# A change to a kernel

A Trainium2 kernel in raw Bass. Each change is traced through the code before it is run; then its result is given, and at the end why.

## The inputs

From the reference program:

~~~python
D_MODEL = 1024
BATCH = 1
SEQ = 2048
DEPTH = 2
MIX_WIDTH = D_MODEL
POOL_WINDOWS = (2, 4, 8, 16)
POOL_WIDTH = MIX_WIDTH // 2
POOL_GROUP = POOL_WIDTH // len(POOL_WINDOWS)
HGRN_WIDTH = MIX_WIDTH - POOL_WIDTH
HGRN_EXPAND = 128
HGRN_HEADS = HGRN_WIDTH // HGRN_EXPAND
HGRN_HEAD_I = HGRN_WIDTH // HGRN_HEADS
HGRN_FDIM = HGRN_HEADS * HGRN_EXPAND
HGRN_CHUNK = 64
EVEN_IN = POOL_WIDTH + 2 * HGRN_FDIM + HGRN_WIDTH + MIX_WIDTH
RWKV_HEAD = 64
RWKV_HEADS = MIX_WIDTH // RWKV_HEAD
DECAY_LORA = 64
ICL_LORA = 64
VALUE_LORA = 32
N_EVEN = (DEPTH + 1) // 2
N_ODD = DEPTH // 2
NORM_EPS = 1e-6
LNX_EPS = 64e-5
F32 = jnp.float32
kernel_name = "hybrid_pool_hgrn2_rwkv7_adaln"
_drawn_inputs = setup_inputs
def setup_inputs(seed: int = 0) -> dict:
    key = jax.random.key(seed)
    ks = iter(jax.random.split(key, 32))
    def nrm(shape, scale):
        return scale * jax.random.normal(next(ks), shape, F32)
    D, W = D_MODEL, MIX_WIDTH
    return {
        "x": nrm((BATCH, SEQ, D), 1.0),
        "c": nrm((BATCH, D), 1.0),
        "ada_w": nrm((DEPTH, D, 3 * D), D ** -0.5),
        "ada_b": nrm((DEPTH, 3 * D), 0.01),
        "pre_g": 1.0 + nrm((DEPTH, D), 0.05),
        "post_g": 1.0 + nrm((DEPTH, D), 0.05),
        "ev_w_in": nrm((N_EVEN, D, EVEN_IN), D ** -0.5),
        "ev_w_out": nrm((N_EVEN, W, D), W ** -0.5),
        "pool_w": nrm((N_EVEN, len(POOL_WINDOWS), POOL_GROUP, POOL_GROUP), POOL_GROUP ** -0.5),
        "pool_scale": 1.0 + nrm((N_EVEN, POOL_WIDTH), 0.1),
        "hgrn_lb_logits": nrm((N_EVEN, HGRN_FDIM), 0.5),
        "hgrn_onorm_g": 1.0 + nrm((N_EVEN, HGRN_WIDTH), 0.05),
        "rw_mu": jax.random.uniform(next(ks), (N_ODD, 6, D), F32),
        "rw_w_rkvz": nrm((N_ODD, 4, D, W), D ** -0.5),
        "rw_w0": jax.random.uniform(next(ks), (N_ODD, W), F32, -5.0, 0.0),
        "rw_w1": nrm((N_ODD, D, DECAY_LORA), D ** -0.5),
        "rw_w2": nrm((N_ODD, DECAY_LORA, W), 0.1 * DECAY_LORA ** -0.5),
        "rw_a0": nrm((N_ODD, W), 0.1),
        "rw_a1": nrm((N_ODD, D, ICL_LORA), D ** -0.5),
        "rw_a2": nrm((N_ODD, ICL_LORA, W), 0.1 * ICL_LORA ** -0.5),
        "rw_k_k": 0.85 + nrm((N_ODD, W), 0.05),
        "rw_k_a": 1.0 + nrm((N_ODD, W), 0.05),
        "rw_r_k": nrm((N_ODD, RWKV_HEADS, RWKV_HEAD), 0.1),
        "rw_lnx_g": 1.0 + nrm((N_ODD, W), 0.05),
        "rw_lnx_b": nrm((N_ODD, W), 0.01),
        "rw_w_out": nrm((N_ODD, W, D), W ** -0.5),
        "rw_v0": nrm((N_ODD - 1, W), 0.1),
        "rw_v1": nrm((N_ODD - 1, D, VALUE_LORA), D ** -0.5),
        "rw_v2": nrm((N_ODD - 1, VALUE_LORA, W), 0.1 * VALUE_LORA ** -0.5),
    }
def setup_inputs(seed=0):
    import zlib
    import numpy as np
    out = dict(_drawn_inputs(seed))
    spreads = {}
    factors = {'ada_b': 2.941,
     'rw_w1': 7.691,
     'rw_w2': 8.0,
     'rw_a0': 2.972,
     'rw_lnx_g': 3.032,
     'rw_lnx_b': 8.0}
    for name, (base, spread) in spreads.items():
        noise = np.random.default_rng([zlib.crc32(name.encode()), seed]).standard_normal(out[name].shape)
        drawn = base * np.exp(spread * noise) if base else spread * noise
        out[name] = jnp.asarray(drawn.astype(out[name].dtype))
    for name, factor in factors.items():
        out[name] = (out[name] * factor).astype(out[name].dtype)
    return out
~~~

## The kernel

This version passes the check below. Parts that the changes do not touch are left out, as marked.

~~~python
from contextlib import ExitStack
import concourse.bass as bass
import concourse.mybir as mybir
from concourse.alu_op_type import AluOpType as ALU
ACT = mybir.ActivationFunctionType
F32 = mybir.dt.float32
I32 = mybir.dt.int32
U8 = mybir.dt.uint8
ds = bass.ds
P = 128
D = 1024
KC = D // P
SEQ = 2048
TB = 512
JT = TB // P
HG = 4
RP = 8
NP = 6
HC = 128
LEVELS = 7
RC = 64
NCH = TB // RC
RN = 2 + 4 * KC
RN_CHAIN = 2 + 2 * KC + 2
GROUPS = [(0, 1), (2,), (3,)]
EARLY_K = [[0, 1, 2, 4, 5, 6], [0, 1, 2, 3, 4, 5, 6]]
EVAC_AT = [[0, 1], [], [], [2], [], [], [3], []]
SLOTS = 8
DECAY = 0.6065306597126334
EPS = 1e-6
LNX_EPS = 64e-5
SS_SCALE = 1e6
HALF_LN_SS = 6.907755278982137
CLAMP = 1e19
ROWS_A = {"ada_b": 0, "pre_g": 48, "c": 64, "pool_scale": 72, "onorm": 76, "lb": 80}
N_A = 84
ROWS_B = {"w0": 0, "a0": 8, "k_k": 16, "k_a": 24, "r_k": 32, "lnx_g": 40, "lnx_b": 48, "mu": 56}
N_B = 104
MU_R, MU_K, MU_V, MU_Z, MU_W, MU_A = range(6)
PROJ_F, PROJ_Q, PROJ_I, PROJ_U, PROJ_GP, PROJ_GH = range(NP)
HP_AT_LEVEL = [12, 14, 17, 20, 23, 26, 29, 32]
HP_AT_POOL, HP_AT_KEYS, HP_AT_CHAIN = 36, 38, 40
PROJ_GROUP = [2, 1, 3, 0, 4, 5]
LORA_SLOT = 7
USES = [(HG if s < NP else 0) + 1 + (1 if s == LORA_SLOT else 0) + 4 + 1 for s in range(SLOTS)]
def use_hgrn(b, g, s):
    return b * USES[s] + g
def use_out0(b, s):
    return b * USES[s] + (HG if s < NP else 0)
def use_lora(b):
    return b * USES[LORA_SLOT] + 1
def use_rwkv(b, pp, s):
    return b * USES[s] + (HG if s < NP else 0) + 1 + (1 if s == LORA_SLOT else 0) + pp
def use_out1(b, s):
    return use_rwkv(b, 4, s)
class Own:
    def __init__(self, eng, sem):
        self.eng, self.sem, self.n = eng, sem, 0
    def __call__(self, ins):
        ins.then_inc(self.sem, 1)
        self.n += 1
        return self.n
    def wait(self, n=None):
        self.eng.wait_ge(self.sem, self.n if n is None else n)
    def restart(self):
        if self.n:
            self.wait()
            self.eng.sem_clear(self.sem)
            self.n = 0
def build(nc, io, n_blocks=SEQ // TB):
    ctx = ExitStack()
    with ctx:
        def sb(name, shape, dt=F32):
            return ctx.enter_context(nc.sbuf_tensor(name, shape, dt))
        bank = [ctx.enter_context(nc.psum_tensor(f"bank{i}", [P, 512], F32)) for i in range(8)]
        MS, XB, UZ, YB = bank[4], bank[5], bank[6], bank[7]
        OB = bank[5]
        LV = [bank[6], bank[7]]
        arena = sb("arena", [P, 4096 + 4104 + 8900])
        xres = arena[:, 0:4096].rearrange("p (j d) -> p j d", j=JT)
        hT = arena[:, 4096:8200].rearrange("p (k t) -> p k t", k=KC)
        xm = sb("xm", [P, 4 * KC * TB])
# ... lines 83 to 86 left out
        reset64 = sb("reset64", [P, TB])
        reset128 = sb("reset128", [P, TB])
        gmask = sb("gmask", [P, 128])
        wmask = sb("wmask", [P, 6, 128])
        lmask = sb("lmask", [P, 8, 128], U8)
        ident = sb("ident", [P, 128])
        ones = sb("ones", [P, 128])
        blk = sb("blk", [P, 128])
        blk64 = sb("blk64", [P, 128])
        PA = sb("PA", [P, N_A])
        PB = sb("PB", [P, N_B])
# ... lines 98 to 111 left out
        Mcur = sb("Mcur", [P, 64])
# ... lines 113 to 118 left out
        def hview(n):
            a = xm[:, pos[0]:pos[0] + n]
            pos[0] += n
            return a
# ... lines 123 to 131 left out
        XN = 4096
        XP = 12288
        XS = 8192
        xmv = [xm[:, i * KC * TB:(i + 1) * KC * TB].rearrange("p (k t) -> p k t", k=KC) for i in range(4)]
        rpos = [0]
        def rview(n):
            a = arena[:, rpos[0]:rpos[0] + n]
            rpos[0] += n
            return a
        r_AR, r_BK = rview(1024), rview(1024)
        r_BKt, r_UV = rview(1024), rview(1024)
        r_Gs = rview(2048)
        r_N, r_L, r_T, r_TT = rview(1024), rview(1024), rview(1024), rview(1024)
        r_sw, r_cs, r_pv, r_av, r_k, r_v, r_r, r_z, r_ta, r_tb, r_km, r_kn, r_bv = (rview(TB) for _ in range(13))
        r_pm = rview(64)
        r_xs = rview(64)
        r_ec = rview(NCH)
        r_y, r_yd = r_L[:, 0:TB], r_L[:, TB:2 * TB]
        r_zs = r_TT[:, 0:TB]
        assert rpos[0] <= 4096 + 4104 + 8900, rpos[0]
        resid = nc.dram_tensor("residual_scratch", [n_blocks, P, JT * D], F32, kind="Internal").ap()
        ada_w = [xm[:, i * 3072:(i + 1) * 3072] for i in range(4)]
        ada_acc = [wring[:, 3 * i:3 * i + 3, :].rearrange("p s n -> p (s n)") for i in range(2)]
        rowsA = wring[:, 3, 0:128]
        rowsB = wring[:, 3, 128:256]
        m_s, m_t, m_x, m_y = (wring[:, 4, i * 128:(i + 1) * 128] for i in range(4))
        i_s, i_t, i_x, i_y = (wring[:, 5, i * 128:(i + 1) * 128].bitcast(I32) for i in range(4))
# ... lines 159 to 161 left out
        m_ge = wring[:, 4, 512:640]
        m_le = wring[:, 4, 640:768]
        names = """su_rows su_post su_iota su_tr su_param su_csig su_cond su_lbe su_acc su_accd su_mm
        su_done passed own_dve own_act own_pool r_save r_load n_std n_xn n_tr n_ev_act n_ev_dve w2_in pw_in
        pw_free hp_ready hp_ev h_sig h_gate h_sp h_en h_enc h_l2 h_lsu h_k h_cum h_ec h_dif h_e h_z h_lv h_lvc h_dk h_ek
        h_kd h_kt h_kdT h_qd h_win h_pp h_po h_pooled h_s h_sz h_o h_osq h_ss h_rn h_y op_ready op_std ob
        xm_k xm_r xa_m xa_r lo_in lo_pe lo_r rp_ready rp_ev w2_free r_ksq ms_ready ms_free r_sig rk_sum v_tok v_tr y_mean y_cent y_var r_rs r_scan r_dec r_arbk r_rk sc_ready
        sc_free r_n0 r_n tr_l l_r inv1 invw invt invtt inv2 invT ch_x ch_xs ch_u ch_us ch_z ch_m ch_pm y_ready y_sb
        r_dsq r_var r_done""".split()
        S = {n: ctx.enter_context(nc.semaphore(n)) for n in names}
        su_ada = [ctx.enter_context(nc.semaphore(f"su_ada{i}")) for i in range(4)]
        x_in = [ctx.enter_context(nc.semaphore(f"x_in{j}")) for j in range(JT)]
        x_pre = [ctx.enter_context(nc.semaphore(f"x_pre{j}")) for j in range(JT)]
        x_out = [ctx.enter_context(nc.semaphore(f"x_out{j}")) for j in range(JT)]
        w_in = [ctx.enter_context(nc.semaphore(f"w_in{s}")) for s in range(SLOTS)]
        w_used = [ctx.enter_context(nc.semaphore(f"w_used{s}")) for s in range(SLOTS)]
# ... lines 178 to 184 left out
        RKVZ = [1, 0, 2, 3]
        MIX_OF = [2, 3, 0, 1]
        def gs_at(c, h):
            return ((2 * (c // 4) + h) * 4 + c % 4) * P
        def second_half(t, lv):
            m = 2 << lv
            return t.rearrange("p (c a x m) -> p c a x m", x=2, m=m, a=P // (2 * m))[:, :, :, 1, :]
        @block.sync
        def _(sp):
            n_rows = 0
# ... lines 195 to 219 left out
            def load(slot, use, src, dst=None):
                sp.wait_ge(w_used[slot], 1 + use)
                sp.dma_start(wring[:, slot, :] if dst is None else dst, src).then_inc(w_in[slot], 16)
            def slot_k(slot):
                return wring[:, slot, :].rearrange("p (k e) -> p k e", k=KC)
# ... lines 225 to 261 left out
        def _(pe):
# ... lines 263 to 310 left out
                def ahead(n):
                    nonlocal done
                    if g + 1 < HG:
                        hgrn_proj(b, g + 1, done, n)
                    elif n > HP_AT_LEVEL[0]:
                        if done <= HP_AT_LEVEL[0]:
                            pe.wait_ge(S["h_y"], 1 + U)
                            pe.wait_ge(S["hp_ev"], 1 + (U + 1) * NP)
                            done = 0
                        out_early(b, 0, done // 2, n // 2)
                    done = n
# ... lines 322 to 403 left out
            def rwkv_proj(b, pp, q, n0, n1, first=False):
                u = b * RP + 2 * pp + q
                for n in range(n0, n1):
                    i, k = (n, 0) if n < 2 else (2 + (n - 2) // KC, (n - 2) % KC)
                    pj = YB if i == 5 else bank[(6 * q + i) % 4]
                    if k == 0 and i < 5:
                        pe.wait_ge(S["rp_ev"], 1 + u * 6 + (i - 3 if i >= 4 else 0))
                    if i < 2:
                        if i == 0:
                            pe.wait_ge(S["w2_in"], (u + 1) * 32)
                            pe.wait_ge(S["lo_r"], 2 * (b + 1))
                        r = slice(64 * i, 64 * i + 64)
                        mm = pe.matmul(pj[:, :], w2a2[r, q, :], lora[r, :], start=True, stop=True)
                    else:
                        s = 4 * q + i - 2
                        if i == 2 and first:
                            pe.wait_ge(S["xm_k"], b * KC + k + 1)
                        if i > 2 and k == 0:
                            pe.wait_ge(S["xm_r"], b * 4 + i - 1)
                        if k == 0:
                            pe.wait_ge(w_in[s], (use_rwkv(b, pp, s) + 1) * 16)
                        w = wring[:, s, :].rearrange("p (k e) -> p k e", k=KC)
                        mm = pe.matmul(pj[:, :], w[:, k, :], xmv[MIX_OF[i - 2]][:, k, :],
                                       start=(k == 0), stop=(k == KC - 1))
                    if i < 2 or k == KC - 1:
                        mm.then_inc(S["rp_ready"], 1)
            def rwkv_norm_mean(u):
                pe.wait_ge(S["y_sb"], u + 1)
                pe.matmul(YB[:, :], blk64[:, :], r_y, start=True, stop=True).then_inc(S["y_mean"], 1)
            def rwkv_norm_var(u):
                pe.wait_ge(S["r_dsq"], u + 1)
                pe.matmul(YB[:, :], blk64[:, :], r_yd, start=True, stop=True).then_inc(S["y_var"], 1)
            def rwkv_prepare(b, pp, q, prev):
# ... lines 437 to 469 left out
                                       r_AR[r, c * P:(c + 1) * P], start=True, stop=True)
                        if c % 4 == 3:
                            mm.then_inc(S["sc_ready"], 1)
                for h in range(2):
                    rwkv_proj(b, pp, q, RN - KC + 6 + h, RN - KC + 7 + h)
                    pe.wait_ge(S["r_n"], u * 2 + h + 1)
                    for c in range(4):
                        mm = pe.transpose(bank[h][:, c * P:(c + 1) * P], r_N[:, (4 * h + c) * P:(4 * h + c + 1) * P], ident[:, :])
                    mm.then_inc(S["tr_l"], 1)
                pe.wait_ge(S["l_r"], (u + 1) * 2)
                for lv in range(5):
                    for h in range(2):
                        pe.wait_ge(S["invT"], u * 12 + 2 * lv + h + 1)
                        for c in range(4):
                            cc = slice((4 * h + c) * P, (4 * h + c + 1) * P)
                            mm = pe.transpose(bank[2 + h][:, c * P:(c + 1) * P], r_T[:, cc], ident[:, :])
                        mm.then_inc(S["invt"], 1)
                        for c in range(4):
                            cc = slice((4 * h + c) * P, (4 * h + c + 1) * P)
                            mm = pe.matmul(bank[h][:, c * P:(c + 1) * P], r_L[:, cc], r_T[:, cc], start=True, stop=True)
                        mm.then_inc(S["inv1"], 1)
                    for h in range(2):
                        pe.wait_ge(S["invtt"], u * 10 + 2 * lv + h + 1)
                        pe.wait_ge(S["invw"], u * 10 + 2 * lv + h + 1)
                        for c in range(4):
                            cc = slice((4 * h + c) * P, (4 * h + c + 1) * P)
                            mm = pe.matmul(bank[h][:, c * P:(c + 1) * P], r_TT[:, cc], r_N[:, cc], start=True, stop=True)
                        mm.then_inc(S["inv2"], 1)
            def rwkv_chunk(b, pp, q, c, nxt):
                def ahead(gap):
                    if nxt is None:
                        e = 4 * len(EARLY_K[1])
                        out_early(b, 1, e * (3 * c + gap) // (3 * NCH), e * (3 * c + gap + 1) // (3 * NCH))
                    else:
                        rwkv_proj(b, *nxt, -(-RN_CHAIN * (3 * c + gap) // (3 * NCH)), -(-RN_CHAIN * (3 * c + gap + 1) // (3 * NCH)))
                u = b * RP + 2 * pp + q
                heads = [(h, slice(64 * h, 64 * h + 64)) for h in range(2)]
                gs = [gs_at(c, h) for h in range(2)]
                a_c, r_c = slice(c * P, c * P + 64), slice(c * P + 64, (c + 1) * P)
                uv = slice(c * P, (c + 1) * P)
                if c == 0:
                    pe.wait_ge(S["invT"], (u + 1) * 12)
                    pe.wait_ge(S["ms_free"], 1 + (u + 1) * 3)
                    pe.wait_ge(S["v_tok"], u + 1)
                    pe.wait_ge(S["rp_ev"], 1 + (u + 1) * 6)
                    pe.wait_ge(S["r_done"], 1 + u)
                for h, r in heads:
                    pe.matmul(XB[r, 0:64], r_Gs[r, gs[h]:gs[h] + 64],
                              r_UV[r, c * P + 64 * h:c * P + 64 * h + 64], start=True, stop=False)
                pe.wait_ge(S["ch_m"], u * (NCH + 1) + c + 1)
                for h, r in heads:
                    mm = pe.matmul(XB[r, 0:64], r_AR[r, a_c], Mcur[r, :], start=False, stop=True)
                mm.then_inc(S["ch_x"], 1)
                for h, r in heads:
                    pe.matmul(YB[r, c * RC:(c + 1) * RC], Mcur[r, :], r_AR[r, r_c], start=True, stop=False)
                ahead(0)
                pe.wait_ge(S["ch_xs"], u * NCH + c + 1)
                for h, r in heads:
                    mm = pe.matmul(UZ[64 - 64 * h:128 - 64 * h, 0:64], r_T[r, c * P + 64 * h:c * P + 64 * h + 64], r_xs[r, :],
                                   start=True, stop=True)
                mm.then_inc(S["ch_u"], 1)
                ahead(1)
                pe.wait_ge(S["ch_us"], u * NCH + c + 1)
                for h, r in heads:
                    mm = pe.matmul(UZ[r, 128:192], r_BKt[:, c * P + 64 * h:c * P + 64 * h + 64],
                                   r_UV[:, c * P + 64 * h:c * P + 64 * h + 64], start=True, stop=True)
                mm.then_inc(S["ch_z"], 1)
                for h, r in heads:
                    mm = pe.matmul(YB[r, c * RC:(c + 1) * RC], r_UV[:, c * P + 64 * h:c * P + 64 * h + 64],
                                   r_Gs[:, gs[h] + 64:gs[h] + P], start=False, stop=True)
                if c == NCH - 1:
                    mm.then_inc(S["y_ready"], 1)
                ahead(2)
            for b in range(n_blocks):
# ... lines 544 to 549 left out
                def chain(pp, q, nxt):
                    for c in range(NCH):
                        rwkv_chunk(b, pp, q, c, nxt)
# ... lines 553 to 572 left out
        def _(act):
# ... lines 574 to 582 left out
            def rstd(out, in_, n, bias, ready):
                own(act.activation(out, in_, ACT.Ln, bias=bias, scale=1.0 / n))
                own.wait()
                act.activation(out, out, ACT.Exp, scale=-0.5).then_inc(ready, 1)
# ... lines 587 to 598 left out
            def norm_evac(b, l):
                n = 2 * b + l
                for k in range(0, KC, 2):
                    act.wait_ge(S["n_tr"], n * KC + k + 1)
                    act.activation(hT[:, k, 1:1 + TB], bank[k % 4][:, :], ACT.Identity, bias=shift[:, l, k:k + 1],
                                   scale=g1[:, l, k:k + 1]).then_inc(S["n_ev_act"], 1)
            def hgrn_evac(b, g, i):
                U, q = b * HG + g, g % 2
                dst = (h_uf[q], h_uq[q], h_vT[q], h_U[q][:, 16:16 + TB], h_ugp[q], h_ugh[q])[i]
                act.wait_ge(S["hp_ready"], U * NP + i + 1)
                act.nop().then_inc(w_used[i], 1)
                act.copy(dst, bank[(NP * q + i) % 4][:, :]).then_inc(S["hp_ev"], 1)
# ... lines 611 to 643 left out
                def ahead(i):
                    if g + 1 < HG:
                        hgrn_evac(b, g + 1, i)
# ... lines 647 to 694 left out
            def lora_act(b):
                act.wait_ge(S["lo_pe"], b + 1)
                act.nop().then_inc(w_used[LORA_SLOT], 1)
                act.activation(lora[0:64, :], MS[0:64, :], ACT.Tanh).then_inc(S["lo_r"], 1)
                act.copy(lora[64:128, :], MS[64:128, :]).then_inc(S["lo_r"], 1)
            def rwkv_evac(b, pp, q, i, n=None):
                u, p = b * RP + 2 * pp + q, 2 * pp + q
                act.wait_ge(S["rp_ready"], u * 6 + (i if n is None else n) + 1)
                if i == 1:
                    act.nop().then_inc(S["w2_free"], 1)
                if i >= 2:
                    act.nop().then_inc(w_used[4 * q + i - 2], 1)
                src = YB[:, :] if i == 5 else bank[(6 * q + i) % 4][:, :]
                if i == 0:
                    ins = act.activation(r_sw, src, ACT.Sigmoid, bias=PB[:, p + ROWS_B["w0"]:p + ROWS_B["w0"] + 1])
                elif i == 1:
                    ins = act.activation(r_av, src, ACT.Sigmoid, bias=PB[:, p + ROWS_B["a0"]:p + ROWS_B["a0"] + 1])
                elif i == 5:
                    ins = act.copy(r_z, src)
                else:
                    ins = act.copy((r_k, r_r, r_v)[i - 2], src)
                ins.then_inc(S["rp_ev"], 1)
            def rwkv_norm_copy(u):
                act.wait_ge(S["y_ready"], u + 1)
                act.copy(r_y, YB[:, :]).then_inc(S["y_sb"], 1)
            def rwkv_norm_square(u):
                act.wait_ge(S["y_cent"], u + 1)
                act.activation(r_yd, r_y, ACT.Square).then_inc(S["r_dsq"], 1)
            def rwkv_norm_ln(u):
                act.wait_ge(S["y_var"], u + 1)
                own(act.activation(r_yd, YB[:, :], ACT.Ln, bias=eps_lnx))
            def rwkv_act(b, pp, q, prev):
# ... lines 727 to 755 left out
                own.wait()
                act.nop().then_inc(S["v_tok"], 1)
                for h in range(2):
                    act.wait_ge(S["ms_ready"], u * 3 + 2 + h)
                    act.copy(r_BKt[:, 512 * h:512 * h + 512], MS[:, :]).then_inc(S["ms_free"], 1)
                act.wait_ge(S["r_n0"], b + 1)
                gv = r_Gs.rearrange("p (a h c e) -> p a h c e", a=2, h=2, e=P)
                nv = r_N.rearrange("p (a c e) -> p a c e", a=2, e=P)
                for a in range(2):
                    act.wait_ge(S["sc_free"], u * 4 + 2 * a + 2)
                    for h in range(2):
                        r, rb = slice(64 * h, 64 * h + 64), slice(64 - 64 * h, 128 - 64 * h)
                        own(act.copy(nv[r, a, :, r], gv[rb, a, h, :, 0:64]))
                    own.wait()
                    act.nop().then_inc(S["r_n"], 1)
                for h in range(2):
                    act.wait_ge(S["tr_l"], u * 2 + h + 1)
                    act.copy(r_L[:, 512 * h:512 * h + 512], bank[h][:, :]).then_inc(S["l_r"], 1)
                act.wait_ge(S["r_done"], 1 + u)
                rwkv_evac(b, pp, q, 5)
                for lv in range(5):
                    for h in range(2):
                        act.wait_ge(S["invt"], u * 10 + 2 * lv + h + 1)
                        act.copy(r_TT[:, 512 * h:512 * h + 512], bank[2 + h][:, :]).then_inc(S["invtt"], 1)
            def rwkv_chain_act(b, pp, q, nxt):
                u = b * RP + 2 * pp + q
                for c in range(NCH):
                    act.wait_ge(S["ch_m"], u * (NCH + 1) + c + 1)
                    act.mul(r_pm, Mcur[:, :], r_ec[:, c:c + 1]).then_inc(S["ch_pm"], 1)
                    if c == 0:
                        act.wait_ge(S["invT"], (u + 1) * 12)
                        act.wait_ge(S["rp_ev"], 1 + (u + 1) * 6)
                        act.activation(r_zs, r_z, ACT.Sigmoid).then_inc(S["r_sig"], 1)
                    if nxt:
                        for i in EVAC_AT[c]:
                            rwkv_evac(b, *nxt, i)
                own.restart()
# ... lines 793 to 839 left out
        def _(dve):
            own = Own(dve, S["own_dve"])
            V = dve
            def step(ins):
                own(ins)
                own.wait()
            V.sem_inc(S["rp_ev"], 1)
# ... lines 847 to 857 left out
            own.wait()
            V.tensor_scalar(ident[:, :], m_x, 0.0, None, ALU.is_equal).then_inc(S["su_iota"], 3)
            own(V.tensor_scalar(blk[:, :], m_x, 64.0, None, ALU.is_lt))
            own(V.tensor_scalar(blk64[:, :], m_x, 64.0, 1.0 / 64, ALU.is_lt, ALU.mult))
# ... lines 862 to 865 left out
            own(V.tensor_tensor(gmask[:, 64:128], m_t[:, 64:128], m_s[:, 64:128], ALU.is_ge))
            for j in range(LEVELS):
                step(V.tensor_scalar(m_ge, m_x, float(1 << j), None, ALU.is_ge))
                if j < 6:
                    own(V.scalar_tensor_tensor(out=wmask[:, j, :], in0=m_x, scalar=float(2 << j), in1=m_ge,
                                               op0=ALU.is_lt, op1=ALU.mult))
                own(V.scalar_tensor_tensor(out=lmask[:, j, :], in0=m_x, scalar=float(2 << j), in1=m_ge,
                                           op0=ALU.is_lt, op1=ALU.mult))
                own.wait()
            own(V.tensor_scalar(i_r2, i_r, 63, None, ALU.bitwise_and))
            own.wait()
            own(V.tensor_scalar(reset64[:, :], i_r2, 1.0, None, ALU.is_ge))
            own.wait()
# ... lines 879 to 937 left out
            def norm_evac(b, l):
                n = 2 * b + l
                for k in range(1, KC, 2):
                    V.wait_ge(S["n_tr"], n * KC + k + 1)
                    V.tensor_scalar(hT[:, k, 1:1 + TB], bank[k % 4][:, :], g1[:, l, k:k + 1], shift[:, l, k:k + 1],
                                    ALU.mult, ALU.add).then_inc(S["n_ev_dve"], 1)
            def hgrn_clamp(b, g):
                U = b * HG + g
                V.wait_ge(S["h_en"], U + 1)
                V.tensor_scalar(h_l2, h_l2, CLAMP, None, ALU.min).then_inc(S["h_enc"], 1)
# ... lines 948 to 955 left out
            def hgrn_output(b, g):
                U, q = b * HG + g, g % 2
                V.wait_ge(S["h_rn"], U + 1)
                step(V.scalar_tensor_tensor(out=h_sqo, in0=OB[:, :], scalar=PA[:, ROWS_A["onorm"] + g:ROWS_A["onorm"] + g + 1],
                                            in1=h_rn, op0=ALU.mult, op1=ALU.mult))
                V.tensor_tensor(yTv[:, g + HG, :], h_sqo, h_sgh[q], ALU.mult).then_inc(S["h_y"], 1)
# ... lines 962 to 1055 left out
                def diff(k):
                    return own(V.tensor_tensor(yTv[:, k, :], hT[:, k, 0:TB], hT[:, k, 1:1 + TB], ALU.subtract))
                def mix_k(dst, mu, k):
                    m = PB[:, ROWS_B["mu"] + mu * KC + k:ROWS_B["mu"] + mu * KC + k + 1]
                    return V.scalar_tensor_tensor(out=xmv[dst][:, k, :], in0=yTv[:, k, :], scalar=m,
                                                  in1=hT[:, k, 1:1 + TB], op0=ALU.mult, op1=ALU.add)
                def mix(dst, mu):
                    for k in range(KC):
                        own(mix_k(dst, mu, k))
                    own.wait()
                    V.nop().then_inc(S["xm_r"], 1)
# ... lines 1067 to 1078 left out
            def rwkv_norm_center(u):
                V.wait_ge(S["y_mean"], u + 1)
                V.tensor_tensor(r_y, r_y, YB[:, :], ALU.subtract).then_inc(S["y_cent"], 1)
            def rwkv_norm_finish(u, p):
                V.wait_ge(S["r_var"], u + 1)
                step(V.tensor_tensor(r_y, r_y, r_yd, ALU.mult))
                step(V.tensor_scalar(r_y, r_y, PB[:, p + ROWS_B["lnx_g"]:p + ROWS_B["lnx_g"] + 1], PB[:, p + ROWS_B["lnx_b"]:p + ROWS_B["lnx_b"] + 1],
                                     ALU.mult, ALU.add))
                step(V.tensor_tensor(r_y, r_y, r_bv, ALU.add))
                V.tensor_tensor(yTv[:, p:p + 1, :], r_y, r_z, ALU.mult).then_inc(S["r_done"], 1)
            def rwkv_prepare(b, pp, q, prev):
                u, p = b * RP + 2 * pp + q, 2 * pp + q
                def par(name):
                    return PB[:, p + ROWS_B[name]:p + ROWS_B[name] + 1]
# ... lines 1093 to 1108 left out
                def cv(t):
                    return t.rearrange("p (c t) -> p c t", t=RC)
# ... lines 1111 to 1121 left out
                own.wait()
                V.nop().then_inc(S["r_arbk"], 1)
                if prev:
                    rwkv_norm_finish(u - 1, p - 1)
                V.wait_ge(S["rp_ev"], 1 + u * 6 + 5)
                V.wait_ge(S["rk_sum"], u + 1)
                own(V.tensor_tensor(r_bv, XB[:, :], r_v, ALU.mult))
                if not prev:
                    V.memset(r_N, 0.0).then_inc(S["r_n0"], 1)
                for i in range(4):
                    V.wait_ge(S["sc_ready"], u * 4 + i + 1)
                    V.tensor_tensor(r_Gs[:, i * 512:(i + 1) * 512].rearrange("p (n e) -> p n e", e=P),
                                    bank[i][:, :].rearrange("p (n e) -> p n e", e=P),
                                    gmask[:, None, :].to_broadcast([P, 4, P]), ALU.mult).then_inc(S["sc_free"], 1)
                V.tensor_copy(Mcur[:, :], Mall[:, p:p + 1, :]).then_inc(S["ch_m"], 1)
                tv, nv = (t.rearrange("p (c e) -> p c e", e=P) for t in (r_T, r_N))
                for h in range(2):
                    hh = slice(4 * h, 4 * h + 4)
                    V.wait_ge(S["r_n"], u * 2 + h + 1)
                    step(V.tensor_tensor(tv[:, hh, :], nv[:, hh, :], wmask[:, 0:1, :].to_broadcast([P, 4, P]), ALU.mult))
                    V.tensor_tensor(tv[:, hh, :], tv[:, hh, :], ident[:, None, :].to_broadcast([P, 4, P]), ALU.add)\
                        .then_inc(S["invT"], 1)
                for lv in range(5):
                    m = 2 << lv
                    nc4, tc4 = (second_half(t, lv) for t in (r_N, r_T))
                    wm = second_half(wmask[:, lv + 1, :], lv).to_broadcast([P, 4, P // (2 * m), m])
                    def half(h):
                        return second_half(bank[h][:, :], lv)
                    for h in range(2):
                        hh = slice(4 * h, 4 * h + 4)
                        V.wait_ge(S["inv1"], u * 10 + 2 * lv + h + 1)
                        V.tensor_tensor(nc4[:, hh], half(h), wm, ALU.mult).then_inc(S["invw"], 1)
                    for h in range(2):
                        hh = slice(4 * h, 4 * h + 4)
                        V.wait_ge(S["inv2"], u * 10 + 2 * lv + h + 1)
                        V.wait_ge(S["invT"], u * 12 + 2 * lv + h + 1)
                        V.tensor_tensor(tc4[:, hh], tc4[:, hh], half(h), ALU.add).then_inc(S["invT"], 1)
            def rwkv_chain(b, pp, q):
                u, p = b * RP + 2 * pp + q, 2 * pp + q
                for c in range(NCH):
                    if c == 2:
                        V.wait_ge(S["r_sig"], u + 1)
                        own(V.tensor_tensor(r_z, r_z, r_zs, ALU.mult))
                    V.wait_ge(S["ch_x"], u * NCH + c + 1)
                    V.tensor_copy(r_xs, XB[:, 0:64]).then_inc(S["ch_xs"], 1)
                    V.wait_ge(S["ch_u"], u * NCH + c + 1)
                    own(V.tensor_copy(r_UV[64:128, c * P:c * P + 64], UZ[64:128, 0:64]))
                    V.tensor_copy(r_UV[0:64, c * P + 64:(c + 1) * P], UZ[0:64, 0:64]).then_inc(S["ch_us"], 1)
                    V.wait_ge(S["ch_z"], u * NCH + c + 1)
                    V.wait_ge(S["ch_pm"], u * NCH + c + 1)
                    V.scalar_tensor_tensor(out=Mcur[:, :], in0=UZ[:, 128:192], scalar=r_ec[:, c:c + 1],
                                           in1=r_pm, op0=ALU.mult, op1=ALU.add).then_inc(S["ch_m"], 1)
                V.wait_ge(S["ch_m"], (u + 1) * (NCH + 1))
                own(V.tensor_copy(Mall[:, p:p + 1, :], Mcur[:, :]))
# ... lines 1176 to 1211 left out
        def _(gp):
            own = Own(gp, S["own_pool"])
            gp.iota(i_s, [[0, 128]], base=0, channel_multiplier=1).then_inc(S["su_iota"], 1)
            gp.iota(i_t, [[1, 128]], base=0, channel_multiplier=0).then_inc(S["su_iota"], 1)
            gp.iota(i_r, [[1, TB]], base=0, channel_multiplier=0).then_inc(S["su_iota"], 1)
            def windows(b, gg, q):
                U, g = b * HG + 2 * gg + q, 2 * gg + q
                uu = h_U[q]
                ws = h_ws.rearrange("p (w t) -> p w t", t=528)
                gp.wait_ge(S["h_pooled"], 1 + U)
                gp.wait_ge(S["hp_ev"], 1 + U * NP + PROJ_U + 1)
                own(gp.tensor_copy(uu[:, 0:16], halo[:, g:g + 1, :]))
                own.wait()
                own(gp.tensor_copy(halo[:, g:g + 1, :], uu[:, TB:TB + 16]))
                src = uu
                for w in range(HG):
                    o = 1 << w
                    lo = 2 * o - 1
                    ins = gp.tensor_tensor(ws[:, w, lo:528], src[:, lo:528], src[:, lo - o:528 - o], ALU.add)
                    own(ins)
                    own.wait()
                    src = ws[:, w, :]
                gp.nop().then_inc(S["h_win"], 1)
                own.restart()
            for b in range(n_blocks):
                gp.wait_ge(S["rp_ev"], 1 + b * RP * 6)
                for j in range(JT):
                    gp.dma_start(xm[:, XP + j * D:XP + (j + 1) * D], x_v[b:b + 1][0][:, j, :]).then_inc(x_pre[j], 16)
                for gg in range(HG // 2):
                    for q in range(2):
                        windows(b, gg, q)
                for k in range(KC):
                    gp.wait_ge(S["xa_m"], b * KC + k + 1)
                    gp.tensor_tensor(xmv[1][:, k, :], xmv[1][:, k, :], hT[:, k, 1:1 + TB], ALU.add).then_inc(S["xa_r"], 1)
_INS = ["x", "c", "ada_w", "ada_b", "pre_g", "post_g", "ev_w_in", "ev_w_out", "pool_w", "pool_scale", "hgrn_lb_logits",
        "hgrn_onorm_g", "rw_mu", "rw_w_rkvz", "rw_w0", "rw_w1", "rw_w2", "rw_a0", "rw_a1", "rw_a2", "rw_k_k", "rw_k_a",
        "rw_r_k", "rw_lnx_g", "rw_lnx_b", "rw_w_out"]
def kernel(**inputs):
# ... lines 1250 to 1255 left out
    for name in _INS:
        a = _np.ascontiguousarray(inputs[name])
        arrays[f"in_{name}"] = a
        io[name] = nc.dram_tensor(f"in_{name}", a.shape, _mybir.dt.from_np(a.dtype), kind="ExternalInput").ap()
    io["out"] = nc.dram_tensor("out_0", (1, SEQ, D), F32, kind="ExternalOutput").ap()
# ... lines 1261 to 1264 left out
~~~

## The check

Each version is built for the chip and then run in the instruction-level simulator with its race detector on. The run must end, and the outputs must be finite and agree with the reference within bounds. A version can fail by a data race, a semaphore race, a deadlock, NaN or inf, wrong values, a read of memory that it has not written, or a refusal by the build. The simulator fills memory that was never written with NaN and refuses most reads of bytes that still belong to an earlier tile.

## Change 1, to the kernel above

~~~diff
--- before.py
+++ after.py
@@ -22,6 +22,8 @@
 NCH = TB // RC
 RN = 2 + 4 * KC
 RN_CHAIN = 2 + 2 * KC + 2
+LV_INV = 5
+ARENA = 15136
 GROUPS = [(0, 1), (2,), (3,)]
 EARLY_K = [[0, 1, 2, 4, 5, 6], [0, 1, 2, 3, 4, 5, 6]]
 EVAC_AT = [[0, 1], [], [], [2], [], [], [3], []]
@@ -76,7 +78,7 @@
         MS, XB, UZ, YB = bank[4], bank[5], bank[6], bank[7]
         OB = bank[5]
         LV = [bank[6], bank[7]]
-        arena = sb("arena", [P, 4096 + 4104 + 8900])
+        arena = sb("arena", [P, ARENA])
         xres = arena[:, 0:4096].rearrange("p (j d) -> p j d", j=JT)
         hT = arena[:, 4096:8200].rearrange("p (k t) -> p k t", k=KC)
         xm = sb("xm", [P, 4 * KC * TB])
@@ -87,7 +89,9 @@
         reset64 = sb("reset64", [P, TB])
         reset128 = sb("reset128", [P, TB])
         gmask = sb("gmask", [P, 128])
-        wmask = sb("wmask", [P, 6, 128])
+        smask = sb("smask", [P, 6, 64], U8)
+        ident64 = sb("ident64", [P, 64])
+        r_Q = sb("r_Q", [P, LV_INV, NCH * 64])
         lmask = sb("lmask", [P, 8, 128], U8)
         ident = sb("ident", [P, 128])
         ones = sb("ones", [P, 128])
@@ -141,14 +145,15 @@
         r_AR, r_BK = rview(1024), rview(1024)
         r_BKt, r_UV = rview(1024), rview(1024)
         r_Gs = rview(2048)
-        r_N, r_L, r_T, r_TT = rview(1024), rview(1024), rview(1024), rview(1024)
+        r_XY = rview(NCH * 128 + 64)
+        r_X, r_Y = r_XY[:, 0:NCH * 64], r_XY[:, NCH * 64:NCH * 128]
         r_sw, r_cs, r_pv, r_av, r_k, r_v, r_r, r_z, r_ta, r_tb, r_km, r_kn, r_bv = (rview(TB) for _ in range(13))
         r_pm = rview(64)
         r_xs = rview(64)
         r_ec = rview(NCH)
-        r_y, r_yd = r_L[:, 0:TB], r_L[:, TB:2 * TB]
-        r_zs = r_TT[:, 0:TB]
-        assert rpos[0] <= 4096 + 4104 + 8900, rpos[0]
+        r_y, r_yd = rview(TB), rview(TB)
+        r_zs = r_yd
+        assert rpos[0] <= ARENA, rpos[0]
         resid = nc.dram_tensor("residual_scratch", [n_blocks, P, JT * D], F32, kind="Internal").ap()
         ada_w = [xm[:, i * 3072:(i + 1) * 3072] for i in range(4)]
         ada_acc = [wring[:, 3 * i:3 * i + 3, :].rearrange("p s n -> p (s n)") for i in range(2)]
@@ -166,7 +171,7 @@
         pw_free hp_ready hp_ev h_sig h_gate h_sp h_en h_enc h_l2 h_lsu h_k h_cum h_ec h_dif h_e h_z h_lv h_lvc h_dk h_ek
         h_kd h_kt h_kdT h_qd h_win h_pp h_po h_pooled h_s h_sz h_o h_osq h_ss h_rn h_y op_ready op_std ob
         xm_k xm_r xa_m xa_r lo_in lo_pe lo_r rp_ready rp_ev w2_free r_ksq ms_ready ms_free r_sig rk_sum v_tok v_tr y_mean y_cent y_var r_rs r_scan r_dec r_arbk r_rk sc_ready
-        sc_free r_n0 r_n tr_l l_r inv1 invw invt invtt inv2 invT ch_x ch_xs ch_u ch_us ch_z ch_m ch_pm y_ready y_sb
+        sc_free x_set iq_ready iq ixy_ready ixy ch_x ch_xs ch_u ch_us ch_z ch_m ch_pm y_ready y_sb
         r_dsq r_var r_done""".split()
         S = {n: ctx.enter_context(nc.semaphore(n)) for n in names}
         su_ada = [ctx.enter_context(nc.semaphore(f"su_ada{i}")) for i in range(4)]
@@ -186,9 +191,14 @@
         MIX_OF = [2, 3, 0, 1]
         def gs_at(c, h):
             return ((2 * (c // 4) + h) * 4 + c % 4) * P
-        def second_half(t, lv):
-            m = 2 << lv
-            return t.rearrange("p (c a x m) -> p c a x m", x=2, m=m, a=P // (2 * m))[:, :, :, 1, :]
+        def first(t, m):
+            return t.rearrange("p (a x m) -> p a x m", x=2, m=m)[:, :, 0, :]
+        def second(t, m):
+            return t.rearrange("p (a x m) -> p a x m", x=2, m=m)[:, :, 1, :]
+        def packed(t, m):
+            return t.rearrange("p (a m) -> p a m", m=m)
+        def half_of(h):
+            return slice(64 * h, 64 * h + 64)
         @block.sync
         def _(sp):
             n_rows = 0
@@ -470,31 +480,43 @@
                                        r_AR[r, c * P:(c + 1) * P], start=True, stop=True)
                         if c % 4 == 3:
                             mm.then_inc(S["sc_ready"], 1)
-                for h in range(2):
-                    rwkv_proj(b, pp, q, RN - KC + 6 + h, RN - KC + 7 + h)
-                    pe.wait_ge(S["r_n"], u * 2 + h + 1)
-                    for c in range(4):
-                        mm = pe.transpose(bank[h][:, c * P:(c + 1) * P], r_N[:, (4 * h + c) * P:(4 * h + c + 1) * P], ident[:, :])
-                    mm.then_inc(S["tr_l"], 1)
-                pe.wait_ge(S["l_r"], (u + 1) * 2)
-                for lv in range(5):
-                    for h in range(2):
-                        pe.wait_ge(S["invT"], u * 12 + 2 * lv + h + 1)
-                        for c in range(4):
-                            cc = slice((4 * h + c) * P, (4 * h + c + 1) * P)
-                            mm = pe.transpose(bank[2 + h][:, c * P:(c + 1) * P], r_T[:, cc], ident[:, :])
-                        mm.then_inc(S["invt"], 1)
-                        for c in range(4):
-                            cc = slice((4 * h + c) * P, (4 * h + c + 1) * P)
-                            mm = pe.matmul(bank[h][:, c * P:(c + 1) * P], r_L[:, cc], r_T[:, cc], start=True, stop=True)
-                        mm.then_inc(S["inv1"], 1)
-                    for h in range(2):
-                        pe.wait_ge(S["invtt"], u * 10 + 2 * lv + h + 1)
-                        pe.wait_ge(S["invw"], u * 10 + 2 * lv + h + 1)
-                        for c in range(4):
-                            cc = slice((4 * h + c) * P, (4 * h + c + 1) * P)
-                            mm = pe.matmul(bank[h][:, c * P:(c + 1) * P], r_TT[:, cc], r_N[:, cc], start=True, stop=True)
-                        mm.then_inc(S["inv2"], 1)
+                rwkv_proj(b, pp, q, RN - KC + 6, RN - KC + 8)
+                rwkv_invert(u)
+            def rwkv_invert(u):
+                def each(g):
+                    return [(c, h, half_of(1 - h), slice(c * 64, c * 64 + 64), (c - 4 * g) * 32)
+                            for c in range(4 * g, 4 * g + 4) for h in range(2)]
+                def product(g, m, rhs):
+                    for c, h, r, cc, at in each(g):
+                        n_c = r_Gs[r, gs_at(c, h):gs_at(c, h) + 64]
+                        mm = pe.matmul(packed(bank[g][r, at:at + 32], m), n_c, first(rhs[r, cc] if rhs is r_X else rhs[r, :], m),
+                                       start=True, stop=True)
+                    mm.then_inc(S["iq_ready"], 1)
+                for g in range(2):
+                    pe.wait_ge(S["sc_free"], u * 4 + 2 * g + 2)
+                    product(g, 1, ident64)
+                for g in range(2):
+                    pe.wait_ge(S["sc_free"], u * 4 + 4)
+                    pe.wait_ge(S["iq"], u * 12 + g + 1)
+                    product(g, 2, r_X)
+                    for c, h, r, cc, at in each(g):
+                        mm = pe.matmul(bank[2 + g][r, 2 * at:2 * at + 64], r_X[r, cc], ident64[r, :], start=True, stop=True)
+                    mm.then_inc(S["ixy_ready"], 1)
+                for lv in range(LV_INV):
+                    m = 2 << lv
+                    for g in range(2):
+                        pe.wait_ge(S["ixy"], u * 12 + 2 * lv + g + 1)
+                        if lv:
+                            product(g, m, r_X)
+                    for g in range(2):
+                        pe.wait_ge(S["iq"], u * 12 + 2 * lv + g + 3)
+                        if lv < LV_INV - 1:
+                            for c, h, r, cc, at in each(g):
+                                pe.matmul(packed(bank[2 + g][r, at:at + 32], m), r_Y[r, cc], first(r_Q[r, lv, cc], m), start=True, stop=True)
+                        for c, h, r, cc, at in each(g):
+                            mm = pe.matmul(packed(bank[2 + g][r, 128 + at:160 + at], m), r_Q[r, lv, cc], second(r_Y[r, cc], m),
+                                           start=True, stop=True)
+                        mm.then_inc(S["ixy_ready"], 1)
             def rwkv_chunk(b, pp, q, c, nxt):
                 def ahead(gap):
                     if nxt is None:
@@ -508,25 +530,25 @@
                 a_c, r_c = slice(c * P, c * P + 64), slice(c * P + 64, (c + 1) * P)
                 uv = slice(c * P, (c + 1) * P)
                 if c == 0:
-                    pe.wait_ge(S["invT"], (u + 1) * 12)
+                    pe.wait_ge(S["ixy"], (u + 1) * 12)
                     pe.wait_ge(S["ms_free"], 1 + (u + 1) * 3)
                     pe.wait_ge(S["v_tok"], u + 1)
                     pe.wait_ge(S["rp_ev"], 1 + (u + 1) * 6)
                     pe.wait_ge(S["r_done"], 1 + u)
                 for h, r in heads:
-                    pe.matmul(XB[r, 0:64], r_Gs[r, gs[h]:gs[h] + 64],
+                    pe.matmul(XB[half_of(1 - h), 0:64], r_Gs[r, gs[h]:gs[h] + 64],
                               r_UV[r, c * P + 64 * h:c * P + 64 * h + 64], start=True, stop=False)
                 pe.wait_ge(S["ch_m"], u * (NCH + 1) + c + 1)
                 for h, r in heads:
-                    mm = pe.matmul(XB[r, 0:64], r_AR[r, a_c], Mcur[r, :], start=False, stop=True)
+                    mm = pe.matmul(XB[half_of(1 - h), 0:64], r_AR[r, a_c], Mcur[r, :], start=False, stop=True)
                 mm.then_inc(S["ch_x"], 1)
                 for h, r in heads:
                     pe.matmul(YB[r, c * RC:(c + 1) * RC], Mcur[r, :], r_AR[r, r_c], start=True, stop=False)
                 ahead(0)
                 pe.wait_ge(S["ch_xs"], u * NCH + c + 1)
                 for h, r in heads:
-                    mm = pe.matmul(UZ[64 - 64 * h:128 - 64 * h, 0:64], r_T[r, c * P + 64 * h:c * P + 64 * h + 64], r_xs[r, :],
-                                   start=True, stop=True)
+                    s = half_of(1 - h)
+                    mm = pe.matmul(UZ[s, 0:64], r_Y[s, c * 64:c * 64 + 64], r_xs[s, :], start=True, stop=True)
                 mm.then_inc(S["ch_u"], 1)
                 ahead(1)
                 pe.wait_ge(S["ch_us"], u * NCH + c + 1)
@@ -758,32 +780,29 @@
                 for h in range(2):
                     act.wait_ge(S["ms_ready"], u * 3 + 2 + h)
                     act.copy(r_BKt[:, 512 * h:512 * h + 512], MS[:, :]).then_inc(S["ms_free"], 1)
-                act.wait_ge(S["r_n0"], b + 1)
-                gv = r_Gs.rearrange("p (a h c e) -> p a h c e", a=2, h=2, e=P)
-                nv = r_N.rearrange("p (a c e) -> p a c e", a=2, e=P)
-                for a in range(2):
-                    act.wait_ge(S["sc_free"], u * 4 + 2 * a + 2)
-                    for h in range(2):
-                        r, rb = slice(64 * h, 64 * h + 64), slice(64 - 64 * h, 128 - 64 * h)
-                        own(act.copy(nv[r, a, :, r], gv[rb, a, h, :, 0:64]))
-                    own.wait()
-                    act.nop().then_inc(S["r_n"], 1)
-                for h in range(2):
-                    act.wait_ge(S["tr_l"], u * 2 + h + 1)
-                    act.copy(r_L[:, 512 * h:512 * h + 512], bank[h][:, :]).then_inc(S["l_r"], 1)
                 act.wait_ge(S["r_done"], 1 + u)
                 rwkv_evac(b, pp, q, 5)
-                for lv in range(5):
-                    for h in range(2):
-                        act.wait_ge(S["invt"], u * 10 + 2 * lv + h + 1)
-                        act.copy(r_TT[:, 512 * h:512 * h + 512], bank[2 + h][:, :]).then_inc(S["invtt"], 1)
+                for g in range(2):
+                    act.wait_ge(S["ixy_ready"], u * 12 + g + 1)
+                    act.copy(r_Y[:, 256 * g:256 * g + 256], bank[2 + g][:, 0:256]).then_inc(S["ixy"], 1)
+                for lv in range(LV_INV):
+                    m = 2 << lv
+                    xy = r_XY[:, 0:NCH * 128 + 2 * m].rearrange("p (z t) -> p z t", z=2)
+                    for g in range(2):
+                        act.wait_ge(S["ixy_ready"], u * 12 + 2 * lv + g + 3)
+                        if lv < LV_INV - 1:
+                            act.copy(xy[:, :, 256 * g:256 * g + 256].rearrange("p z (a x m) -> p z a x m", x=2, m=m)[:, :, :, 0, :],
+                                     bank[2 + g][:, 0:256].rearrange("p (z a m) -> p z a m", z=2, m=m)).then_inc(S["ixy"], 1)
+                        else:
+                            act.copy(second(r_Y[:, 256 * g:256 * g + 256], m),
+                                     packed(bank[2 + g][:, 128:256], m)).then_inc(S["ixy"], 1)
             def rwkv_chain_act(b, pp, q, nxt):
                 u = b * RP + 2 * pp + q
                 for c in range(NCH):
                     act.wait_ge(S["ch_m"], u * (NCH + 1) + c + 1)
                     act.mul(r_pm, Mcur[:, :], r_ec[:, c:c + 1]).then_inc(S["ch_pm"], 1)
                     if c == 0:
-                        act.wait_ge(S["invT"], (u + 1) * 12)
+                        act.wait_ge(S["ixy"], (u + 1) * 12)
                         act.wait_ge(S["rp_ev"], 1 + (u + 1) * 6)
                         act.activation(r_zs, r_z, ACT.Sigmoid).then_inc(S["r_sig"], 1)
                     if nxt:
@@ -866,12 +885,22 @@
             own(V.tensor_tensor(gmask[:, 64:128], m_t[:, 64:128], m_s[:, 64:128], ALU.is_ge))
             for j in range(LEVELS):
                 step(V.tensor_scalar(m_ge, m_x, float(1 << j), None, ALU.is_ge))
-                if j < 6:
-                    own(V.scalar_tensor_tensor(out=wmask[:, j, :], in0=m_x, scalar=float(2 << j), in1=m_ge,
-                                               op0=ALU.is_lt, op1=ALU.mult))
                 own(V.scalar_tensor_tensor(out=lmask[:, j, :], in0=m_x, scalar=float(2 << j), in1=m_ge,
                                            op0=ALU.is_lt, op1=ALU.mult))
                 own.wait()
+            own(V.tensor_tensor(ident64[:, :], m_t[:, 0:64], m_s[:, 0:64], ALU.is_equal))
+            own(V.tensor_tensor(i_x[:, 0:64], i_y[:, 0:64], i_s[:, 0:64], ALU.bitwise_xor))
+            own(V.tensor_tensor(m_le[:, 0:64], m_s[:, 0:64], m_t[:, 0:64], ALU.is_gt))
+            own.wait()
+            own(V.tensor_copy(m_x[:, 0:64], i_x[:, 0:64]))
+            own(V.tensor_copy(r_Q.rearrange("p l (c e) -> p (l c) e", e=64),
+                              ident64[:, None, :].to_broadcast([P, LV_INV * NCH, 64])))
+            own.wait()
+            step(V.tensor_tensor(m_x[:, 0:64], m_x[:, 0:64], m_le[:, 0:64], ALU.mult))
+            for j in range(LV_INV + 1):
+                step(V.tensor_scalar(m_ge[:, 0:64], m_x[:, 0:64], float(1 << j), None, ALU.is_ge))
+                step(V.scalar_tensor_tensor(out=smask[:, j, :], in0=m_x[:, 0:64], scalar=float(2 << j), in1=m_ge[:, 0:64],
+                                            op0=ALU.is_lt, op1=ALU.mult))
             own(V.tensor_scalar(i_r2, i_r, 63, None, ALU.bitwise_and))
             own.wait()
             own(V.tensor_scalar(reset64[:, :], i_r2, 1.0, None, ALU.is_ge))
@@ -1126,36 +1155,21 @@
                 V.wait_ge(S["rp_ev"], 1 + u * 6 + 5)
                 V.wait_ge(S["rk_sum"], u + 1)
                 own(V.tensor_tensor(r_bv, XB[:, :], r_v, ALU.mult))
-                if not prev:
-                    V.memset(r_N, 0.0).then_inc(S["r_n0"], 1)
                 for i in range(4):
                     V.wait_ge(S["sc_ready"], u * 4 + i + 1)
                     V.tensor_tensor(r_Gs[:, i * 512:(i + 1) * 512].rearrange("p (n e) -> p n e", e=P),
                                     bank[i][:, :].rearrange("p (n e) -> p n e", e=P),
                                     gmask[:, None, :].to_broadcast([P, 4, P]), ALU.mult).then_inc(S["sc_free"], 1)
                 V.tensor_copy(Mcur[:, :], Mall[:, p:p + 1, :]).then_inc(S["ch_m"], 1)
-                tv, nv = (t.rearrange("p (c e) -> p c e", e=P) for t in (r_T, r_N))
-                for h in range(2):
-                    hh = slice(4 * h, 4 * h + 4)
-                    V.wait_ge(S["r_n"], u * 2 + h + 1)
-                    step(V.tensor_tensor(tv[:, hh, :], nv[:, hh, :], wmask[:, 0:1, :].to_broadcast([P, 4, P]), ALU.mult))
-                    V.tensor_tensor(tv[:, hh, :], tv[:, hh, :], ident[:, None, :].to_broadcast([P, 4, P]), ALU.add)\
-                        .then_inc(S["invT"], 1)
-                for lv in range(5):
-                    m = 2 << lv
-                    nc4, tc4 = (second_half(t, lv) for t in (r_N, r_T))
-                    wm = second_half(wmask[:, lv + 1, :], lv).to_broadcast([P, 4, P // (2 * m), m])
-                    def half(h):
-                        return second_half(bank[h][:, :], lv)
-                    for h in range(2):
-                        hh = slice(4 * h, 4 * h + 4)
-                        V.wait_ge(S["inv1"], u * 10 + 2 * lv + h + 1)
-                        V.tensor_tensor(nc4[:, hh], half(h), wm, ALU.mult).then_inc(S["invw"], 1)
-                    for h in range(2):
-                        hh = slice(4 * h, 4 * h + 4)
-                        V.wait_ge(S["inv2"], u * 10 + 2 * lv + h + 1)
-                        V.wait_ge(S["invT"], u * 12 + 2 * lv + h + 1)
-                        V.tensor_tensor(tc4[:, hh], tc4[:, hh], half(h), ALU.add).then_inc(S["invT"], 1)
+                def level(g, k, m, dst):
+                    V.wait_ge(S["iq_ready"], u * 12 + 2 * k + g + 1)
+                    V.copy_predicated(first(dst[:, 256 * g:256 * g + 256], m).rearrange("p (c a) m -> p c a m", c=4),
+                                      first(smask[:, k, :], m)[:, None].to_broadcast([P, 4, 32 // m, m]),
+                                      packed(bank[g][:, 0:128], m).rearrange("p (c a) m -> p c a m", c=4)).then_inc(S["iq"], 1)
+                V.wait_ge(S["x_set"], u + 1)
+                for k in range(LV_INV + 1):
+                    for g in range(2):
+                        level(g, k, 1 << k, r_Q[:, k - 1, :] if k else r_X)
             def rwkv_chain(b, pp, q):
                 u, p = b * RP + 2 * pp + q, 2 * pp + q
                 for c in range(NCH):
@@ -1243,6 +1257,13 @@
                 for k in range(KC):
                     gp.wait_ge(S["xa_m"], b * KC + k + 1)
                     gp.tensor_tensor(xmv[1][:, k, :], xmv[1][:, k, :], hT[:, k, 1:1 + TB], ALU.add).then_inc(S["xa_r"], 1)
+                gp.wait_ge(S["r_save"], (b + 1) * 16)
+                gp.wait_ge(S["xm_r"], (b + 1) * 4)
+                gp.wait_ge(S["xa_r"], (b + 1) * KC)
+                for u in range(b * RP, (b + 1) * RP):
+                    gp.wait_ge(S["iq_ready"], u * 12)
+                    gp.tensor_copy(r_X.rearrange("p (c e) -> p c e", e=64), ident64[:, None, :].to_broadcast([P, NCH, 64]))\
+                        .then_inc(S["x_set"], 1)
 _INS = ["x", "c", "ada_w", "ada_b", "pre_g", "post_g", "ev_w_in", "ev_w_out", "pool_w", "pool_scale", "hgrn_lb_logits",
         "hgrn_onorm_g", "rw_mu", "rw_w_rkvz", "rw_w0", "rw_w1", "rw_w2", "rw_a0", "rw_a1", "rw_a2", "rw_k_k", "rw_k_a",
         "rw_r_k", "rw_lnx_g", "rw_lnx_b", "rw_w_out"]
~~~

### Trace

1. The diff in order.
- `LV_INV = 5` and `ARENA = 15136` are added, and the arena shrinks from 17100 to 15136 floats.
- `wmask` goes. `smask` (U8), `ident64` and `r_Q` come.
- `r_N, r_L, r_T, r_TT` go and `r_XY` comes. `r_y, r_yd` get their own space, and `r_zs` now aliases `r_yd`.
- Semaphores `r_n0 r_n tr_l l_r inv*` become `x_set iq_ready iq ixy_ready ixy`.
- The view helpers change.
- PE: `rwkv_invert` uses banks 0 to 3; in the chunk, XB rows are swapped and `r_Y` is used.
- ACT: copies fill `r_Y` and the strided X/Y view.
- DVE: masks are built in setup, and `copy_predicated` fills `r_X` and `r_Q`.
- Pool: `r_X` is set to identity once per `u`.

2. Arena layout. Before the vectors: 4 × 1024 + 2048 = 6144, and `r_XY` takes 1088, reaching 7232. Thirteen views of 512 reach 13888, `r_pm`, `r_xs`, `r_ec` reach 14024, and `r_y, r_yd` reach 15048, within 15136. SBUF per partition: the arena frees 7856 B and `wmask` 3072 B. `r_Q` takes 10240 B, `ident64` 256 B, `smask` 384 B. The total is 48 B smaller, so space is no issue.

3. Setup masks. `m_le = m_s > m_t` selects row above column, and the product with the xor leaves the strictly lower part. `smask[j]` keeps 2^j <= xor < 2^(j+1). `r_Q` receives identity after `own.wait()` on `ident64`. The lines that fill `i_y` and reduce `m_s` by 64 are left out; nothing printed contradicts them.

4. Algebra. Is X the transpose of Y at each level? Level 0 puts N^T at even columns of X, and Y = X^T comes from `matmul(..., r_X, ident64)`. At lv 0, m = 2, the Q block is masked N^T X. New X first halves are Y^T Q and new Y second halves are Q^T Y, which gives T + T N T. At lv 4, m = 32, only Y is completed, and only Y is read later. The recurrence agrees with the removed one.

5. Strided view. With m = 2, `xy` has length 1028, so z = 1 starts at 514, which is `r_Y` offset 2: the second halves. At m = 16 it starts at 528 and length 1056 fits 1088. Bank columns 0:128 and 128:256 match z = 0 and z = 1. Each group writes `at` = 0, 32, 64, 96 on both partition halves, so no column is read unwritten.

6. Counts for one u. `iq_ready`: 2 + 2 + 4 × 2 = 12. `iq`: 6 × 2 = 12. `ixy_ready` and `ixy`: 2 + 10 = 12. At lv 2, PE waits `iq` 7 + g, which is level k = 3. DVE at k = 3 waits `iq_ready` 7 + g, posted by the lv 2 product. At lv 4 the last `iq` wait is 12. No cycle appears, and all counts close.

7. Bank sharing. Could a product overwrite bank[g] while DVE reads it? The lv 1 product waits `ixy` 3 + g, which ACT posts only after PE had passed `iq` 3 + g. Banks 2 and 3 are rewritten only after the matching `ixy`. Initial use waits `sc_free` u*4+4 before bank 2. The next projection in the chain follows `ixy` (u+1)*12. Closed.

8. Chain partitions. For h = 0, XB now occupies 64:128, `r_xs` and `r_Y` use the same half, and UZ lands at 64:128, where `r_UV[64:128, c*P:...]` takes U. The two row tiles write disjoint quadrants, as the Trainium skill's PSUM page requires. Closed.

9. `r_zs = r_yd`. ACT writes it at c == 0 after having waited `r_done` 1 + u, hence after DVE read `r_yd` in the finish of u-1. DVE consumes it at c == 2, before `y_cent` permits the Square write. Closed.

10. Pool and `r_X`. At 6144, X overlaps hT (4096:8200). Pool waits `r_save`, `xm_r` (b+1)*4 and `xa_r`, so every mix has read hT. For later u, `iq_ready` u*12 follows the last product that reads X. DVE waits `x_set`. Closed.

11. The vectors moved as well. Does `r_sw` now share bytes with hT? It was at 10240 and is now 7232:7744. hT chunk 6 is 4096 + 6*513 = 7174 to 7687 and chunk 7 is 7687 to 8200. Both overlap. `r_cs`, 7744:8256, overlaps chunk 7 too.

12. Who writes `r_sw` first in a block? `act.activation(r_sw, src, ACT.Sigmoid, ...)` in `rwkv_evac`, whose only printed wait is `rp_ready`. The PE matmul for i = 0 waits `w2_in`, `rp_ev` and `lo_r` 2(b+1), and neither place waits `xm_r`. Unlike the Pool write of step 10, this ACT write got no new wait.

13. Who still reads hT? `mix_k` reads `hT[:, k, 1:1 + TB]` for k = 0..7. By `MIX_OF = [2, 3, 0, 1]`, z goes to `xmv[1]`, the buffer in which Pool completes the `xa_r` mix that appears to feed the lora matmuls. The z mix must then follow those matmuls. PE waits `xm_r` b*4+4 only at i = 5, and i = 4 reuses the bank of i = 0, so i = 0 is evacuated without depending on z.

14. First trip, b = 0, from `lo_pe` = 1. ACT does a Tanh and a copy, PE one matmul, then ACT writes `r_sw`. DVE in parallel runs z mixes k = 0..7, reading 7232:7744 at k = 6 and 7. Nothing printed orders the two. The mix call order and part of `rwkv_act` are left out, so an unseen wait on `xm_r` cannot be excluded.

15. Weighing. The inversion's algebra, counts, banks and X hand-over close. The open place is the relocated `r_sw` over hT chunks 6 and 7: an ACT write against a DVE read, in the first projection of every block. The forecast is a data race there, with reserve for the unseen ACT lines.

Verdict before the run: it fails with a data race (chance of passing: 38 in 100).

### Result

The version failed with a data race.

~~~text
RaceCondition: Single-core race (core 0)
WRITE(arena) without proper synchronization with prior op READ(arena) which is DVE instruction #409, but this WRITE is only synchronized with DVE instructions through #394.
Prior Instruction I-26040 : DVE TensorScalarPtr out=[dt.float32@xm_set+7168:[[16384, 128], [1, 512]]] in=[dt.float32@yT_set+3072:[[4096, 128], [1, 512]], dt.float32@PB_set+86:[[104, 128], [1, 1]], dt.float32@arena_set+7175:[[15136, 128], [1, 512]]] op0=AluOpType.mult reverse0=False op1=AluOpType.add reverse1=False apply_transpose=False is_tensor_scalar_addr=False is_scalar_tensor_tensor=True is_tensor_tensor_scan=False negate_second_output=False  update:S[own_dve]++1
Current Instruction I-20944 : ACT Activation wait:S[rp_ready]>=3 out=[dt.float32@arena_set+7232:[[15136, 128], [1, 512]]] in=[dt.float32@bank0_set:[[512, 128], [1, 512]], dt.float32@PB_set:[[104, 128], [1, 1]], 1, 0] func=ActivationFunctionType.Sigmoid  update:S[rp_ev]++1
~~~

## Trying a fix

Steps 11 to 15 of the trace found this fault. The write at 7232 is r_sw; the read at 7175, 512 long, is chunk 6 of hT in the mix into xmv[1]. ACT has DVE ordered through #394, short of #409. The first vectors must lie past 8200; only late-written ones may overlap hT.

~~~diff
--- before.py
+++ after.py
@@ -148,9 +148,9 @@
         r_XY = rview(NCH * 128 + 64)
         r_X, r_Y = r_XY[:, 0:NCH * 64], r_XY[:, NCH * 64:NCH * 128]
+        r_y, r_yd = rview(TB), rview(TB)
         r_sw, r_cs, r_pv, r_av, r_k, r_v, r_r, r_z, r_ta, r_tb, r_km, r_kn, r_bv = (rview(TB) for _ in range(13))
         r_pm = rview(64)
         r_xs = rview(64)
         r_ec = rview(NCH)
-        r_y, r_yd = rview(TB), rview(TB)
         r_zs = r_yd
         assert rpos[0] <= ARENA, rpos[0]
~~~

r_y and r_yd take 7232 to 8256, so r_sw and r_cs start past hT. The old r_y and r_yd overlapped chunks 6 and 7 too. Their first write in a block, r_zs, follows the i = 5 projection, which waits xm_r b*4+4, so all mixes have read hT. The total stays 15048 and no count changes. The risk is a fault hidden behind this one, in the hand-over of r_X or in left-out users of the arena; it is modest. Chance of passing: 83 in 100.

The patched version passed the check.

The run confirms that the patch cures the fault in the simulator; the patched version was not run on a chip. It adds no wait, keeps the inversion and the smaller arena, and gives up nothing of the change. `r_cs`, which overlapped chunk 7 of hT, moves out as well. That the wait on `xm_r` b*4+4 covers every read of hT rests on the left-out mix calls; the pass supports it. "must lie past 8200" is too strong: `r_sw` could stay at 7232 if its write waited for the last mix of the block.

## Why change 1 failed

The deciding rule comes from the message and the code: reused bytes that one engine reads and another overwrites need a wait, or a chain of waits, that covers the last reader. Before the change `r_sw` began at 10240, above hT, so its place protected these lines and no wait had to. A chip could be harmed too (not run). The Trainium skill's architecture overview calls unsynced concurrent access a real hazard, and the z mix could read sigmoid values.

The trace in hindsight. Step 11 decided the case by moving the trace from the Pool write of `r_X` to the relocated vectors. Steps 12 and 13 then found the missing `xm_r` order and the z mix as the late reader.

Step 14 is false in "PE one matmul, then ACT writes `r_sw`". The message shows `wait:S[rp_ready]>=3`, so three projection results had been posted before this write.

Steps 13 and 14 rested on the left-out mix order and the left-out part of `rwkv_act`. The result settles that doubt: the named pair is z at k = 6 against `r_sw`, with no hidden wait covering it. The pass of the patched version, which leaves the inversion as it was, supports steps 4 to 10 in the simulator.

To carry over. When an arena is shrunk and views are repacked over a buffer that is still live, compute every view's new range, including views whose own code is unchanged. For each overlap, find the wait, chain of waits or explicit drain that puts the view's first write after the old buffer's last use on every engine, and, in a loop, the buffer's next write after the view's last use.
